# A change to a kernel

A Trainium2 kernel in raw Bass. Each change is traced through the code before it is run; then its result is given, and at the end why.

## The inputs

From the reference program:

~~~python
D_MODEL = 1024
BATCH = 1
SEQ = 256
DEPTH = 1
GRID_W = 64
CTX_LEN = 256
EPS = 1e-6
N_MOD = 6
SGU_WIDTH = 1024
SGU_CHUNK = 128
SGU_GROUPS = 8
SGU_GROUP_DIM = SGU_WIDTH // SGU_GROUPS
GLA_HEADS = 4
GLA_KEY_DIM = D_MODEL // 2
GLA_VAL_DIM = D_MODEL
GLA_HEAD_K = GLA_KEY_DIM // GLA_HEADS
GLA_HEAD_V = GLA_VAL_DIM // GLA_HEADS
GLA_RANK = 16
GLA_GATE_NORMALIZER = 16.0
GLA_CHUNK = 64
D_FF = 2816
CONV_K = 3
IN_SPLITS = (SGU_WIDTH, SGU_WIDTH, GLA_KEY_DIM, GLA_VAL_DIM, D_MODEL, D_MODEL, GLA_KEY_DIM, GLA_VAL_DIM, 2 * GLA_RANK)
D_IN = sum(IN_SPLITS)
OFF_KVG = sum(IN_SPLITS[:6])
DEPTH_2 = 2
N_MIXERS = 2
N_META = 16
GDN_HEADS = 8
GDN_HEAD_DIM = 128
GDN_WIDTH = GDN_HEADS * GDN_HEAD_DIM
GDN_CONV = 4
CHUNK = 64
META_PAD = (-N_META) % CHUNK
SC_WIDTH = D_MODEL
SC_CONV = 3
FFN_CONV = 3
N_LAYERS_A = (DEPTH_2 + 1) // 2
N_LAYERS_B = DEPTH_2 // 2
ALPHA = (2.0 * DEPTH_2) ** 0.25
BETA_INIT = (8.0 * DEPTH_2) ** -0.25
LN_EPS = 1e-5
RMS_EPS = 1e-6
L2_EPS = 1e-6
def setup_inputs(seed=0):
    out = dict(first_inputs(seed))
    for name, value in second_inputs(seed + 1).items():
        if name != "x":
            out[name + "_2"] = value
    return out
def setup_inputs(seed=0):
    import zlib
    import numpy as np
    out = dict(_drawn_inputs(seed))
    spreads = {}
    factors = {'c_ctx': 3.712,
     'b_ada': 4.296,
     'sgu_ln_g': 7.745,
     'sgu_ln_b': 64.0,
     'sgu_b': 3.903,
     'gla_b2': 8.0,
     'gla_norm_g': 4.202,
     'ffn_conv_b': 8.0,
     'a_norm_2': 22.965}
    for name, (base, spread) in spreads.items():
        noise = np.random.default_rng([zlib.crc32(name.encode()), seed]).standard_normal(out[name].shape)
        drawn = base * np.exp(spread * noise) if base else spread * noise
        out[name] = __import__('jax').numpy.asarray(drawn.astype(out[name].dtype))
    for name, factor in factors.items():
        out[name] = (out[name] * factor).astype(out[name].dtype)
    return out
~~~

## The kernel

This version passes the check below. Parts that the changes do not touch are left out, as marked.

~~~python
from contextlib import ExitStack
import numpy as np
import concourse.bass as bass
from concourse import mybir
F32 = mybir.dt.float32
F32R = mybir.dt.float32r
I32 = mybir.dt.int32
ALU = mybir.AluOpType
ACT = mybir.ActivationFunctionType
ds = bass.ds
P = 128
D = 1024
KD = D // P
N1 = 256
META = 16
N2 = META + N1
FF = 2816
KF = FF // P
HG, DK, DV = 4, 128, 256
RANK = 16
GC = 64
GRID = 64
HN = 8
ALPHA = 4.0 ** 0.25
SLOTS = 4
UB = 8
CHUNKS = [(0, 128), (128, 128), (256, 16)]
# ... lines 28 to 53 left out
LOG2P = 7
def bass_two_blocks(nc, a, out):
    ctx = ExitStack()
    with ctx:
        base = nc.sbuf_base + (-nc.sbuf_base) % 64
        where = [base]
        def at(name, shape, offset, dt=F32):
            return nc.alloc_sbuf_tensor_at(name, shape, dt, offset=offset)
# ... lines 62 to 71 left out
        area_a = where[0]
        a_hi = sb("a_hi", [P, KD, 2 * N1], F32R)
        a_lo = sb("a_lo", [P, KD, 2 * N1], F32R)
        ident = sb("ident", [P, P])
        averages = sb("averages", [P, 4, P])
        over_d, over_dv, over_dh, ones = (averages[:, i] for i in range(4))
        levels = sb("levels", [P, LOG2P + 1, P])
# ... lines 79 to 86 left out
        eps6 = sb("eps6", [P, 2])
# ... lines 88 to 99 left out
        area_s = where[0]
        sq = sb("sq", [P, KD, N2])
        arena = where[0]
# ... lines 103 to 157 left out
        gbuf = at("gbuf", [P, 2, N2], off + 6528)
        gfull = at("gfull", [P, 2, N2], off + 8704)
        ucv = at("ucv", [P, KD, N2], arena)
        pbuf = at("pbuf", [P, 2, N2], off + 8704)
# ... lines 162 to 170 stand in the diff
        s2 = at("s2", [P, HN, P], arena + 60928)
        sel = at("sel", [HN, HN, P], arena + 65024)
        tok = at("tok", [HN, 10, N2], arena + 69120)
        tokm = at("tokm", [HN, N2], arena + 80000)
        toks = at("toks", [P, 3, 5, HN], arena + 81088)
# ... lines 176 to 178 left out
        wba = at("wba", [P, KD, 2 * HN], arena + 81728)
        pick = at("pick", [P, HN, HN], arena + 82240)
        cb = []
        for c, (_, cn) in enumerate(CHUNKS):
            B = {}
            if c < 2:
# ... lines 185 to 192 stand in the diff
                B["kbeg"] = at("kbeg2", [P, HN, P], area_s)
                B["vb"] = at("vb2", [P, HN, P], area_s + 4096)
                for i, n in enumerate(("mt", "qkd", "tt", "uu", "ml0", "ml1", "dd")):
                    B[n] = at(f"{n}_2", [P, HN, cn], area_c + 512 * i)
                B["yy"] = at("yy2", [P, HN, cn // 2], area_c + 3584)
            cb.append(B)
        vnew2 = at("vnew2", [P, HN, P], area_x)
        banks = [ctx.enter_context(nc.psum_tensor(f"bank{i}", [P, 512], F32)) for i in range(8)]
        def sems(names):
            return [sem(n) for n in names.split()]
        landed = [sem(f"landed{i}") for i in range(SLOTS)]
        hi_ready, lo_ready, unit_used, banks_free = sems("hi_ready lo_ready unit_used banks_free")
        first_in, small_in, w2_in, c_in, ctx_in, x_in, wlr_in = sems("first_in small_in w2_in c_in ctx_in x_in wlr_in")
        sgu_in, h_in, gdn_in, fills = sems("sgu_in h_in gdn_in fills")
        ada_in = sems("ada_in0 ada_in1")
        row_in = sems("row_in0 row_in1 row_in2 row_in3 row_in4 row_in5")
        modrow_ready, mod_flipped = sems("modrow_ready mod_flipped")
        ada_done, mod_taken, gain_ready, row_used, csil_ready, masks_ready = sems(
            "ada_done mod_taken gain_ready row_used csil_ready masks_ready")
        full_ready, xr_ready = sems("full_ready xr_ready")
        act_seq, dve_seq = sems("act_seq dve_seq")
        sq_ready, ms_ready, std_ready, mean_ready, cent_ready, normed = sems(
            "sq_ready ms_ready std_ready mean_ready cent_ready normed")
        split_hi, split_ready = sems("split_hi split_ready")
        w2_ready, w2_split, wlr_ready, wlr_rest, lr_hi, sc_clear = sems("w2_ready w2_split wlr_ready wlr_rest lr_hi sc_clear")
        lr_done, lr_ready, z_done, t_ready, log_ready, decay_ready = sems(
            "lr_done lr_ready z_done t_ready log_ready decay_ready")
        vs_var, vs_std, vn_ready, sgu_done, mixed_used, gated = sems("vs_var vs_std vn_ready sgu_done mixed_used gated")
        diff_ready, exps_ready, kd_ready, ks_ready, qk_ready = sems("diff_ready exps_ready kd_ready ks_ready qk_ready")
        kt_done, kt_ready, sc_done, sc_ready, o_done, o_taken, up_done, st0_ready, st1_ready = sems(
            "kt_done kt_ready sc_done sc_ready o_done o_taken up_done st0_ready st1_ready")
        osq_ready, oms_done, ostd_ready, ob_ready, merged = sems("osq_ready oms_done ostd_ready ob_ready merged")
        conv_seq, conv_done, act_done, glu_done, g_rounded, g_ready = sems(
            "conv_seq conv_done act_done glu_done g_rounded g_ready")
        p_used, u_seq = sems("p_used u_seq")
        conv4_seq, conv4_done, conv4_act = sems("conv4_seq conv4_done conv4_act")
# ... lines 229 to 242 stand in the diff
        whole = (a_hi, a_lo)
        half0 = (a_hi[:, :, 0:N1], a_lo[:, :, 0:N1])
        half1 = (a_hi[:, :, N1:], a_lo[:, :, N1:])
        def out_of(name):
            return TILE0[name] + TILES_OF[name] + 4
# ... lines 248 to 253 stand in the diff
        vnews = [cb[0]["ml0"], cb[1]["ml0"], vnew2]
        def octet(bs, cols, rows):
            per = HN // len(bs)
            return [(slice(per * i, per * i + per),
                     banks[b][0:rows, 0:per * cols].rearrange("p (h m) -> p h m", h=per)) for i, b in enumerate(bs)]
        def quad(bank, cols, rows=None):
# ... lines 260 to 262 left out
        def _(sp):
# ... lines 264 to 288 left out
            u0 = 0
            for name, parts in STREAMS:
# ... lines 291 to 361 left out
                if first * 4 < n:
                    with sp.Fori(first, n // 4) as it:
                        for s in range(SLOTS):
                            sp.wait_ge(lo_ready, it * 4 + (u0 + s - 3))
# ... lines 366 to 372 left out
        def _(pool):
            pool.memset(zeros[:], 0.0).then_inc(fills, 1)
            pool.memset(eps6[:, 0:1], 1e-6).then_inc(fills, 1)
            pool.memset(eps6[:, 1:2], 1e-5).then_inc(fills, 1)
            pool.sem_inc(banks_free, SLOTS)
            pool.sem_inc(u_seq, 2)
            pool.sem_inc(p_used, 2)
# ... lines 380 to 389 left out
            pool.wait_ge(fills, 4)
            for i in range(3):
                for d in range(2):
# ... lines 393 to 409 stand in the diff
                    pool.wait_ge(y_done, STEP[lv - 2, c] + 1)
                pool.tensor_tensor(cb[c][f"ml{lv % 2}"][0:cn], cb[c]["mt"][0:cn],
                                   levels[0:cn, lv, 0:cn].unsqueeze(1).broadcast_to([cn, HN, cn]), ALU.mult) \
# ... lines 413 to 415 left out
        def _(pe):
            mm = nc.tensor.matmul
            def three(dst, pairs):
                n = 0
                last = 3 * len(pairs) - 1
# ... lines 421 to 425 left out
            def gather(to, t):
                bank, src, n, ready, base = to
# ... lines 428 to 431 left out
            def gather_last(to, done):
                bank, src, n, ready, base = to
# ... lines 434 to 437 left out
            def lin(name, n, ops, split=None, to=None, its=None, tiles=None):
                u0, t0 = UNIT0[name], TILE0[name]
                if to:
                    gather_first(to)
                def tile(it, s):
                    pe.wait_ge(lo_ready, it * 4 + (u0 + s + 1))
                    pe.wait_ge(banks_free, it * 4 + (t0 + s + 1))
                    m = 0
                    for k in range(KD):
                        if s == 0 and split is not None:
                            pe.wait_ge(split_ready, 8 * split + k + 1)
                        for w_, x_ in ((w_hi, ops[0]), (w_hi, ops[1]), (w_lo, ops[0])):
                            ins = mm(banks[s][:, 0:n], w_[:, s, k], x_[:, k, 0:n], start=(m == 0), stop=(m == 3 * KD - 1))
                            m += 1
                    ins.then_inc(unit_used, 1)
                    if to and s >= 2:
                        for i in ((0, 1), (2,))[s - 2]:
                            gather(to, it * 4 + i)
                if tiles:
                    for t in range(*tiles):
                        tile(t // SLOTS, t % SLOTS)
                    return
                with pe.Fori(*(its or (0, TILES_OF[name] // 4))) as it:
                    for s in range(SLOTS):
                        tile(it, s)
            def lin_tokens(name, tiles, pair=None):
                u0, t0 = UNIT0[name], TILE0[name]
                def two(it, s):
                    pe.wait_ge(lo_ready, it * 4 + (u0 + s + 2))
                    pe.wait_ge(banks_free, it * 4 + (t0 + s + 2))
                    for t in range(tiles):
                        dst = banks[s + t * 2 // tiles][:, 256 * (t % (tiles // 2)):][:, 0:256] \
                            .rearrange("p (u m) -> p u m", u=2)
                        tk = slice(t * P, t * P + P)
# ... lines 472 to 484 left out
            def down(i, n, to):
                name = f"down{i}"
                u0, t0 = UNIT0[name], TILE0[name]
# ... lines 488 to 599 left out
            def outputs():
# ... lines 601 to 603 left out
                for blk in range(2):
                    for hh in range(HG):
                        for half in range(2):
                            c0, col = ((hh % 2) * 2 + half) * P, hh * DV + half * P
# ... lines 608 to 661 left out
            lin("a_in", N2, whole, S_H, its=(0, 6))
            pe.wait_ge(gdn_in, 96)
            for j in range(2):
                for k in range(KD):
# ... lines 666 to 715 stand in the diff
                    for i in range(heads.stop - heads.start):
                        ins = nc.tensor.transpose(dst[:, i], cb[c][src][0:cn, heads.start + i], ident[0:cn, 0:cn])
                ins.then_inc(dst_sem, 1)
            def wait_flip(n):
# ... lines 720 to 726 stand in the diff
                before = {c: STEP[lv - 1, c] if lv > 1 else None for c in now}
                for c in now:
                    cn, B, i = CHUNKS[c][1], cb[c], STEP[lv, c]
# ... lines 730 to 739 left out
                for c in now:
                    cn, B, i = CHUNKS[c][1], cb[c], STEP[lv, c]
# ... lines 742 to 752 left out
            def w_t(c):
                cn, B = CHUNKS[c][1], cb[c]
# ... lines 755 to 761 left out
            for c, (c0, cn) in enumerate(CHUNKS):
                B, tk = cb[c], slice(c0, c0 + cn)
# ... lines 764 to 767 left out
                for heads, dst in octet((0, 1), P, cn):
                    for i in range(4):
                        hh = heads.start + i
                        ins = mm(dst[:, i], B["uu"][0:cn, hh], B["vb"][0:cn, hh], start=True, stop=(c == 0))
                        if c:
                            ins = mm(dst[:, i], B["tt"][:, hh], s2[:, hh], start=False, stop=True)
# ... lines 774 to 779 stand in the diff
                    pe.wait_ge(ov_taken, c)
                if c < 2:
                    for heads, dst in octet((6, 7), P, P):
                        for i in range(4):
                            hh = heads.start + i
                            ins = mm(dst[:, i], B["kdc"][0:cn, hh], vnew[0:cn, hh], start=True, stop=True)
                for heads, dst in octet((2, 3), cn, P):
                    for i in range(4):
                        hh = heads.start + i
                        ins = mm(dst[:, i], vnew[0:cn, hh], B["qkd"][0:cn, hh], start=True, stop=(c == 0))
# ... lines 790 to 804 stand in the diff
            down(1, N2, mean("down1"))
            ln_norm(LN0 + 1)
            lin("b_cx", N2, whole, S_LN1)
            lin("b_b", N2, whole)
            lin("b_out", N2, (u_hi, u_lo), S_U, mean("b_out"))
# ... lines 810 to 814 left out
        def _(act):
            act_n = [0]
            def link(ins):
                act_n[0] += 1
                ins.then_inc(act_seq, 1)
                act.wait_ge(act_seq, act_n[0])
            def fn(out_, in_, f, **kw):
                return nc.scalar.activation(out_, in_, f, **kw)
            def round_unit(u, s):
                act.wait_ge(landed[s], u * 4 + 16 - 4 * s)
                fn(w_hi[:, s], w_raw[:, s], ACT.Copy).then_inc(hi_ready, 1)
            def lin(name, evac, its=None, after=None):
                u0 = UNIT0[name]
                with act.Fori(*(its or (0, TILES_OF[name] // 4))) as it:
                    for s in range(SLOTS):
                        act.wait_ge(unit_used, it * 4 + (u0 + s + 1))
                        if evac is not None:
                            evac(it * 4 + s, s)
                        round_unit(it * 4 + (u0 + s + 4), s)
                        if after is not None:
                            after(it * 4 + s)
            def down(i, after=None):
                u0 = UNIT0[f"down{i}"]
# ... lines 838 to 852 left out
            def split(i, dst, src, ready, count, shift=None):
                for k in range(KD):
                    act.wait_ge(ready, count + k + 1)
                    if shift is None:
                        ins = fn(dst[:, k], src[:, k], ACT.Copy)
                    else:
                        ins = fn(dst[:, k], src[:, k], ACT.Identity, bias=shift(k))
                    ins.then_inc(split_hi, 1)
            def a_of(n):
                return a_hi[:, :, 0:n]
# ... lines 863 to 869 left out
            def root(i, n, e):
                act.wait_ge(ms_ready, i + 1)
                c0, bank = (N1, 4) if i == RMS_CTX else (0, 5)
# ... lines 873 to 913 left out
            def units(name, evac, a_, b_):
                u0 = UNIT0[name]
                for u in range(a_, b_):
                    act.wait_ge(unit_used, u0 + u + 1)
                    evac(u, u % SLOTS)
                    round_unit(u0 + u + 4, u % SLOTS)
# ... lines 920 to 1002 left out
            for b in range(2):
                act.wait_ge(oms_done, b + 1)
                fn(orstd[:, 2 * b:2 * b + 2], banks[4 + b][:, :].rearrange("p (h t) -> p h t", h=2), ACT.Sqrt,
                   bias=eps6[:, 0:1]).then_inc(ostd_ready, 1)
# ... lines 1007 to 1020 left out
            def ffn(i, n, f, w_center, bias):
                name = f"up{i}"
                u0, j0 = UNIT0[name], KF * i
# ... lines 1024 to 1027 left out
                def tiles(it, first):
# ... lines 1029 to 1057 left out
            u0 = UNIT0["a_in"]
            def qkv_tiles(it, first):
                for s in range(SLOTS):
                    act.wait_ge(unit_used, it * 4 + (u0 + s + 1))
                    if not first:
                        act.wait_ge(conv4_act, it * 4 + (s - 3))
                    fn(conva[:, s], banks[s][:, 0:N2], ACT.Copy)
                    fn(convc[:, s], banks[s][:, 0:N2], ACT.Copy, scale=pv[:, ds(it * 4 + (PV["a_conv"] + 3 * 24 + s), 1)]) \
                        .then_inc(banks_free, 1)
                    round_unit(it * 4 + (u0 + s + 4), s)
            def qkv_activate(it):
                for s in range(SLOTS):
                    act.wait_ge(conv4_done, it * 4 + (s + 1))
                    fn(qkv[:, ds(it * 4 + s, 1)], convc[:, s].unsqueeze(1), ACT.Silu).then_inc(conv4_act, 1)
            nc.scalar.preload_act_table(ACT.Silu)
            qkv_tiles(0, True)
# ... lines 1074 to 1083 stand in the diff
            fn(tok[:, 1], banks[7][0:HN, 0:N2], ACT.Identity, bias=hb[:, 1:2]).then_inc(tok_act, 1)
            fn(hb[:, 2:3], hb[:, 0:1], ACT.Exp).then_inc(tok_act, 1)
            act.wait_ge(tok_act, 2)
# ... lines 1087 to 1114 stand in the diff
                heads, src = octet(INV[c][1], cn, cn)[0]
                fn(cb[c][dst][0:cn, heads], src, ACT.Copy).then_inc(u_ready_act, 1)
            for c in range(3):
                flipped(c, "tt", c)
            for lv in range(1, LOG2P):
                now = [c for c in range(3) if (lv, c) in STEP]
                for c in now:
                    cn = CHUNKS[c][1]
                    act.wait_ge(y_done, STEP[lv, c] + 1)
                    _, src = octet((INV[c][0],), cn // 2, cn)[0]
# ... lines 1125 to 1130 stand in the diff
                fn(vnews[c][0:cn, heads], src, ACT.Copy).then_inc(vnew_act, 1)
                if c < 2:
                    cn1 = CHUNKS[c + 1][1]
                    act.wait_ge(wt_done, c + 1)
# ... lines 1135 to 1149 stand in the diff
                    act.wait_ge(cent_ready, 8 * (i - LN0) + k + 1)
                    fn(sq[:, k], h[:, k], ACT.Square).then_inc(sq_ready, 1)
                root(i, N2, 1)
            ln(LN0)
# ... lines 1154 to 1158 left out
            u0 = UNIT0["b_cx"]
            with act.Fori(0, 4) as it:
                for s in range(SLOTS):
                    act.wait_ge(unit_used, it * 4 + (u0 + s + 1))
                    act.wait_ge(p_used, it * 2 + (s // 2 + 1))
                    fn((abuf if s % 2 == 0 else vbuf)[:, s // 2], banks[s][:, 0:N2], ACT.Copy).then_inc(banks_free, 1)
                    round_unit(it * 4 + (u0 + s + 4), s)
            def round_u(t):
                act.wait_ge(banks_free, t + (TILE0["b_b"] + 5))
                fn(u_hi[:, ds(t, 1)], ucv[:, ds(t, 1)], ACT.Copy).then_inc(split_hi, 1)
# ... lines 1169 to 1177 left out
        def _(dve):
            v = nc.vector
            dve_n = [0]
            def link(ins):
                dve_n[0] += 1
                ins.then_inc(dve_seq, 1)
                dve.wait_ge(dve_seq, dve_n[0])
            def lanes(ap, k):
                return ap.unsqueeze(1).broadcast_to([ap.shape[0], k, ap.shape[-1]])
            def col(name, i):
                return pv[:, PV[name] + i:PV[name] + i + 1]
            def remainder(i, k, ops, src, shift=None):
                dve.wait_ge(split_hi, k + (8 * i + 1))
                tile = ds(k, 1)
                hi, lo = ops[0][:, tile].bitcast(F32), ops[1][:, tile]
                if shift is None:
                    ins = v.tensor_tensor(lo, src, hi, ALU.subtract)
                else:
                    ins = v.scalar_tensor_tensor(lo, src, shift, hi, ALU.add, ALU.subtract)
                ins.then_inc(split_ready, 1)
            def whole_of(n):
                return (a_hi[:, :, 0:n], a_lo[:, :, 0:n])
# ... lines 1200 to 1238 left out
            mid, last = slice(2 * RANK, 4 * RANK), slice(4 * RANK, 6 * RANK)
# ... lines 1240 to 1389 left out
            def lin(name, take):
                u0 = UNIT0[name]
                with dve.Fori(0, TILES_OF[name] // 4) as it:
                    for s in range(SLOTS):
                        dve.wait_ge(unit_used, it * 4 + (u0 + s + 1))
                        take(it * 4 + s, s)
# ... lines 1396 to 1423 left out
            def ffn(i, n, taps):
                t0, j0, nt = TILE0[f"up{i}"], KF * i, len(taps)
                c0 = conv_links[0]
# ... lines 1427 to 1467 left out
            with dve.Fori(0, 6) as it:
                for m in range(3):
                    for s in range(SLOTS):
                        if m == 0:
                            dve.wait_ge(banks_free, it * 4 + (t0 + s + 5))
# ... lines 1473 to 1486 left out
            for ci, (c0, cn) in enumerate(CHUNKS):
                ins = v.tensor_copy(glast[:, ci:ci + 1], tok[:, 1, c0 + cn - 1:c0 + cn])
            link(ins)
            for ci, (c0, cn) in enumerate(CHUNKS):
                ins = v.tensor_scalar(tok[:, 3, c0:c0 + cn], tok[:, 1, c0:c0 + cn], glast[:, ci:ci + 1], -1.0,
# ... lines 1492 to 1550 stand in the diff
                cn = CHUNKS[c][1]
                dve.wait_ge(ut_done, n_ + 1)
                heads, src = octet(INV[c][1], cn, cn)[1]
                v.tensor_copy(cb[c][dst][0:cn, heads], src).then_inc(u_ready_dve, 1)
            for c in range(3):
                flipped(c, "tt", c)
            for lv in range(1, LOG2P):
                now = [c for c in range(3) if (lv, c) in STEP]
                for c in now:
                    cn = CHUNKS[c][1]
                    dve.wait_ge(ty_done, STEP[lv, c] + 1)
                    _, src = octet((INV[c][0],), cn // 2, cn)[0]
                    tt = firsts(cb[c]["tt"][0:cn], lv)
                    v.tensor_tensor(tt, tt, src.rearrange("p h (n b) -> p h n b", b=2 ** lv), ALU.subtract) \
# ... lines 1565 to 1570 stand in the diff
                v.tensor_copy(vnews[c][0:cn, heads], src).then_inc(vnew_dve, 1)
                if c == 2:
                    break
# ... lines 1574 to 1577 left out
                else:
                    decay = glb[:, :, c:c + 1].broadcast_to([P, HN, P])
                    link(v.tensor_tensor(s2[:], s2[:], decay, ALU.mult))
# ... lines 1581 to 1597 stand in the diff
            def ln(i, split, gains, shifts, first):
                j = i - LN0
                dve.wait_ge(mean_ready, j + 1)
                for k in range(KD):
                    v.tensor_tensor(h[:, k], h[:, k], banks[4][:, 0:N2], ALU.subtract).then_inc(cent_ready, 1)
# ... lines 1603 to 1621 left out
            with dve.Fori(0, 4) as it:
                for p in range(2):
                    dve.wait_ge(banks_free, it * 4 + (t0 + 2 * p + 6))
# ... lines 1625 to 1659 left out
def _layout(i):
# ... lines 1661 to 1664 left out
    tiles = {"w_u": 8, "w_vs": 8, "w_q": 4, "w_r": 8, "w_ga": 8, "w_gb": 8, "w_k": 4, "w_v": 8}
# ... lines 1666 to 1668 left out
    pair = [t for j in range(KF) for t in (j, KF + j)]
    parts["up0"] = _units(f(i["ffn_w_up"])[0], pair)
    a_in = f(i["a_w_in_2"])[0]
# ... lines 1672 to 1729 left out
~~~

## The check

Each version is built for the chip and then run in the instruction-level simulator with its race detector on. The run must end, and the outputs must be finite and agree with the reference within bounds. A version can fail by a data race, a semaphore race, a deadlock, NaN or inf, wrong values, a read of memory that it has not written, or a refusal by the build. The simulator fills memory that was never written with NaN and refuses most reads of bytes that still belong to an earlier tile. The race detector takes semaphore waits and drains, with what follows from them, as order. Queue order serves between TensorE's matmuls and transposes, except in the row-tile case below; on another engine it does not order a compute instruction's write after an earlier compute instruction's read, whatever the distance. It also counts as data races, when nothing orders them, two engines on one PSUM bank and 32-partition quadrant, reads included; two matmuls from different row tiles of one tiling mode into one bank and quadrant; and two Pool instructions in which different Q7 cores both read or both write the same 16 partitions, the cores being counted from each operand's start partition. A wait on an engine's compute instruction covers its earlier compute instructions. Most reads of SBUF or PSUM bytes last written under another tensor's name are refused, padding included.

## Change 1, to the kernel above

~~~diff
--- before.py
+++ after.py
@@ -162,9 +162,10 @@
         u_hi = at("u_hi", [P, KD, N2], arena + 8704, F32R)
         u_lo = at("u_lo", [P, KD, N2], arena + 17408, F32R)
         qkv = at("qkv", [P, 24, N2], arena)
-        kb = at("kb", [P, HN, N2], arena + 26112)
+        ksq = at("ksq", [P, HN, N2], arena + 26112)
         qg = at("qg", [P, HN, N2], arena + 34816)
         sz = at("sz", [P, HN, N2], arena + 43520)
+        osq2 = at("osq2", [P, HN, N2], arena)
         convc = at("convc", [P, 4, N2], arena + 43520)
         on = at("on", [P, HN, N2], arena + 52224)
         conva = at("conva", [P, 4, N2], arena + 52224)
@@ -185,8 +186,9 @@
                 for i, n in enumerate(("kbeg", "kdc", "vb", "mt")):
                     B[n] = at(f"{n}{c}", [P, HN, P], area_a + 16384 * c + 4096 * i)
                 B["qkd"] = at(f"qkd{c}", [P, HN, P], area_x + 4096 * c)
-                for i, n in enumerate(("tt", "uu", "ml0", "ml1")):
-                    B[n] = at(f"{n}_{c}", [P, HN, P], arena + 16384 * c + 4096 * i)
+                for i, n in enumerate(("tt", "ml0", "ml1")):
+                    B[n] = at(f"{n}_{c}", [P, HN, P], arena + 12288 * c + 4096 * i)
+                B["uu"] = at(f"uu_{c}", [P, HN, P], arena + 26112 + 4096 * c)
                 B["dd"] = at(f"dd{c}", [P, HN, P], arena + 52224 + 4096 * c)
                 B["yy"] = at(f"yy{c}", [P, HN, P // 2], arena + 52224 + 2048 * c)
             else:
@@ -229,14 +231,14 @@
         ba_done, tok_act, gcum_ready, tok_ready, tokx_done, toks_ready = sems(
             "ba_done tok_act gcum_ready tok_ready tokx_done toks_ready")
         qsq_ready, qss_done, qstd_ready, bc_done, bc_used = sems("qsq_ready qss_done qstd_ready bc_done bc_used")
-        pre_done, pre_used, dcy_used, dcy_exp, mt_ready, uu_init = sems(
-            "pre_done pre_used dcy_used dcy_exp mt_ready uu_init")
+        pre_done, pre_used, dcy_exp, vb_ready, uu_pool, uu_dve = sems(
+            "pre_done pre_used dcy_exp vb_ready uu_pool uu_dve")
         ml_ready, y_done, y_ready, ty_done, ty_used, ut_done = sems("ml_ready y_done y_ready ty_done ty_used ut_done")
         u_ready_act, u_ready_dve, vnew_act, vnew_dve = sems("u_ready_act u_ready_dve vnew_act vnew_dve")
         wt_done, wt_ready, vn_done, ov_done, ov_taken, s2_ready = sems(
             "wt_done wt_ready vn_done ov_done ov_taken s2_ready")
-        onorm_sq, onorm_done, onorm_std, onorm_r, ob2_done, on_used, sz_ready = sems(
-            "onorm_sq onorm_done onorm_std onorm_r ob2_done on_used sz_ready")
+        onorm_sq, onorm_done, onorm_ms, onorm_std, onorm_r, ob2_done, on_used, sz_ready = sems(
+            "onorm_sq onorm_done onorm_ms onorm_std onorm_r ob2_done on_used sz_ready")
         out_ready, stored = sems("out_ready stored")
         RMS_CTX, RMS_X, RMS_F, RMS_END, LN0 = 0, 1, 2, 3, 4
         S_X, S_GU, S_O, S_MERGED, S_F, S_H, S_ON, S_LN0, S_LN1, S_U, S_LN2 = range(11)
@@ -248,6 +250,10 @@
         STEPS = [(lv, c) for lv in range(1, LOG2P) for c, (_, cn) in enumerate(CHUNKS) if 2 ** lv < cn]
         STEP = {step: i for i, step in enumerate(STEPS)}
         FLIPS = list(range(len(CHUNKS))) + [c for _, c in STEPS]
+        G_ROWS, K_TOK, K_K, K_Q, V_TOK = range(5)
+        def stage_banks(c, stage):
+            b = 4 + 2 * ((5 * c + stage) % 2)
+            return (b, b + 1)
         INV = [(0, (1, 2)), (3, (4, 5)), (6, (7,))]
         def firsts(ap, lv):
             return ap.rearrange("p h (n two b) -> p h n two b", two=2, b=2 ** lv)[:, :, :, 0]
@@ -393,17 +399,13 @@
                     r0 = 2 * RANK * i + RANK * d
                     pool.dma_start(w2[r0:r0 + RANK, d], a["gla_w2"][d]).then_inc(w2_in, 16)
             remainders(SLOTS, ahead)
-            for c, (_, cn) in enumerate(CHUNKS):
-                B = cb[c]
-                uu, mt = B["uu"][0:cn], B["mt"][0:cn]
-                pool.wait_ge(mt_ready, c + 1)
-                if c < 2:
-                    pool.wait_ge(pre_used, 15)
-                pool.tensor_tensor(uu, mt, levels[0:cn, 0, 0:cn].unsqueeze(1).broadcast_to([cn, HN, cn]), ALU.mult) \
-                    .then_inc(uu_init, 1)
-                pool.wait_ge(uu_init, 2 * c + 1)
-                pool.tensor_tensor(uu, ident[0:cn, 0:cn].unsqueeze(1).broadcast_to([cn, HN, cn]), uu, ALU.subtract) \
-                    .then_inc(uu_init, 1)
+            uu, mt = cb[0]["uu"][:], cb[0]["mt"][:]
+            pool.wait_ge(pre_used, K_K + 1)
+            pool.tensor_tensor(uu, mt, levels[:, 0].unsqueeze(1).broadcast_to([P, HN, P]), ALU.mult).then_inc(uu_pool, 1)
+            pool.wait_ge(uu_pool, 1)
+            pool.tensor_tensor(uu, ident[:].unsqueeze(1).broadcast_to([P, HN, P]), uu, ALU.subtract).then_inc(uu_pool, 1)
+            pool.wait_ge(pre_used, 12)
+            pool.wait_ge(vb_ready, 3)
             for i, (lv, c) in enumerate(STEPS):
                 cn = CHUNKS[c][1]
                 if lv > 2:
@@ -666,50 +668,56 @@
                     ins = mm(banks[6 + j][0:HN, 0:N2], wba[:, k, j * HN:(j + 1) * HN], h[:, k],
                              start=(k == 0), stop=(k == KD - 1))
                 ins.then_inc(ba_done, 1)
-            lin("a_in", N2, whole, its=(6, 8))
-            pe.wait_ge(qsq_ready, 2)
-            for j, src in enumerate((sq, kb)):
+            def head_rows(bank, src, n0, n1, done):
                 for hh in range(HN):
-                    ins = mm(banks[4 + j][0:HN, 0:N2], pick[:, hh], src[:, hh], start=(hh == 0), stop=(hh == HN - 1))
-                ins.then_inc(qss_done, 1)
+                    ins = mm(banks[bank][0:HN, n0:n1], pick[:, hh], src[:, hh, n0:n1], start=(hh == 0), stop=(hh == HN - 1))
+                ins.then_inc(done, 1)
+            pe.wait_ge(qsq_ready, 1)
+            head_rows(4, ksq, 0, N2, qss_done)
+            lin("a_in", N2, whole, tiles=(24, 28))
             pe.wait_ge(tok_ready, 1)
             for ci, (c0, cn) in enumerate(CHUNKS):
-                for j, r in enumerate((0, 1, 4, 3, 7)):
+                for j, r in enumerate((7, 1, 2, 3, 8)):
                     ins = nc.tensor.transpose(banks[6][0:cn, (5 * ci + j) * HN:(5 * ci + j + 1) * HN],
                                               tok[:, r, c0:c0 + cn], ident[0:HN, 0:HN])
             ins.then_inc(tokx_done, 1)
             for hh in range(HN):
                 ins = mm(banks[7][:, 3 * hh:3 * hh + 3], sel[:, hh], glast[:, 0:3], start=True, stop=True)
             ins.then_inc(tokx_done, 1)
-            for i in range(3 * HN):
-                j, hh = divmod(i, HN)
-                if i >= 4:
-                    pe.wait_ge(bc_used, i - 3)
-                mm(banks[i % 4][:, 0:N2], sel[:, hh], tok[:, (9, 8, 6)[j]], start=True, stop=True).then_inc(bc_done, 1)
-            pe.wait_ge(toks_ready, 2)
-            n = 0
-            for ci, (c0, cn) in enumerate(CHUNKS):
+            pe.wait_ge(qsq_ready, 2)
+            head_rows(5, sq, 0, N2, qss_done)
+            for hh in range(HN):
+                if hh < 4:
+                    pe.wait_ge(*((qstd_ready, 1), (qstd_ready, 2), (toks_ready, 1), (toks_ready, 2))[hh])
+                else:
+                    pe.wait_ge(bc_used, hh - 3)
+                mm(banks[4 + hh % 4][:, 0:N2], sel[:, hh], tok[:, 2], start=True, stop=True).then_inc(bc_done, 1)
+            pe.wait_ge(bc_used, HN)
+            for c, (c0, cn) in enumerate(CHUNKS):
                 tk = slice(c0, c0 + cn)
                 for stage in range(5):
-                    if n < 4:
-                        pe.wait_ge(bc_used, 24)
-                    else:
-                        pe.wait_ge(pre_used, n - 3)
-                    pair = (2 * (n % 4), 2 * (n % 4) + 1)
-                    width = P if stage in (1, 2) else cn
-                    for heads, dst in octet(pair, width, cn):
+                    if 5 * c + stage >= 2:
+                        last_c, last = divmod(5 * c + stage - 2, 5)
+                        if last == V_TOK:
+                            pe.wait_ge(vb_ready, last_c + 1)
+                        else:
+                            pe.wait_ge(pre_used, 4 * last_c + last + 1)
+                    for heads, dst in octet(stage_banks(c, stage), P if stage in (K_TOK, V_TOK) else cn, cn):
                         for i in range(4):
                             hh = heads.start + i
-                            if stage == 0:
+                            if stage == G_ROWS:
                                 ins = mm(dst[:, i], sel[:, hh, 0:cn], tok[:, 1, tk], start=True, stop=True)
-                            elif stage in (1, 2):
-                                ins = nc.tensor.transpose(dst[:, i], qkv[:, 8 * stage + hh, tk], ident[:])
+                            elif stage in (K_TOK, V_TOK):
+                                ins = nc.tensor.transpose(dst[:, i], qkv[:, (8 if stage == K_TOK else 16) + hh, tk], ident[:])
                             else:
-                                src = kb if stage == 3 else qkv
-                                ins = mm(dst[:, i], qkv[:, 8 + hh, tk], src[:, hh, tk], start=True, stop=True)
+                                ins = mm(dst[:, i], qkv[:, 8 + hh, tk], qkv[:, (8 if stage == K_K else 0) + hh, tk],
+                                         start=True, stop=True)
                     ins.then_inc(pre_done, 1)
-                    n += 1
-            pe.wait_ge(pre_used, 15)
+                    if c == 0 and stage < 4:
+                        lin("a_in", N2, whole, tiles=(28 + stage, 29 + stage))
+            pe.wait_ge(pre_used, 12)
+            pe.wait_ge(vb_ready, 3)
+            pe.wait_ge(banks_free, out_of("a_in"))
             def flip(c, src, dst_sem):
                 cn = CHUNKS[c][1]
                 for heads, dst in octet(INV[c][1], cn, cn):
@@ -720,7 +728,10 @@
                 pe.wait_ge(u_ready_act, n + 1)
                 pe.wait_ge(u_ready_dve, sum(c < 2 for c in FLIPS[:n + 1]))
             for c in range(3):
-                pe.wait_ge(uu_init, 2 * c + 2)
+                if c == 0:
+                    pe.wait_ge(uu_pool, 2)
+                else:
+                    pe.wait_ge(uu_dve, 2 * c)
                 flip(c, "uu", ut_done)
             for lv in range(1, LOG2P):
                 now = [c for c in range(3) if (lv, c) in STEP]
@@ -774,6 +785,9 @@
                 ins.then_inc(vn_done, 1)
                 if c < 2:
                     w_t(c + 1)
+                if c == 2:
+                    pe.wait_ge(onorm_sq, 2)
+                    head_rows(4, osq2, 0, N1, onorm_done)
                 pe.wait_ge(vnew_act, c + 1)
                 pe.wait_ge(vnew_dve, c + 1)
                 if c:
@@ -790,15 +804,20 @@
                         if c:
                             ins = mm(dst[:, i], s2[:, hh], qg[:, hh, tk], start=False, stop=True)
                 ins.then_inc(ov_done, 1)
-            pe.wait_ge(onorm_sq, 1)
+            pe.wait_ge(onorm_sq, 3)
+            head_rows(5, osq2, N1, N2, onorm_done)
+            pe.wait_ge(onorm_r, 1)
+            for i in range(4):
+                if i >= 2:
+                    pe.wait_ge(on_used, i - 1)
+                for j in range(2):
+                    ins = mm(banks[6 + i % 2][:, j * N1:(j + 1) * N1], sel[:, 2 * i + j], tok[:, 5, 0:N1], start=True, stop=True)
+                ins.then_inc(ob2_done, 1)
+            pe.wait_ge(onorm_r, 2)
+            pe.wait_ge(ov_taken, 3)
             for hh in range(HN):
-                ins = mm(banks[4][0:HN, 0:N2], pick[:, hh], sq[:, hh], start=(hh == 0), stop=(hh == HN - 1))
-            ins.then_inc(onorm_done, 1)
-            pe.wait_ge(onorm_r, 1)
-            for hh in range(HN):
-                if hh >= 3:
-                    pe.wait_ge(on_used, hh - 2)
-                mm(banks[5 + hh % 3][:, 0:N2], sel[:, hh], tok[:, 5], start=True, stop=True).then_inc(ob2_done, 1)
+                ins = mm(banks[3][:, 16 * hh:16 * hh + 16], sel[:, hh], tok[:, 5, N1:N2], start=True, stop=True)
+            ins.then_inc(ob2_done, 1)
             lin("a_out", N2, whole, S_ON, mean("a_out"))
             ln_norm(LN0)
             lin("up1", N2, whole, S_LN0)
@@ -1074,10 +1093,9 @@
             with act.Fori(1, 6) as it:
                 qkv_activate(it - 1)
                 qkv_tiles(it, False)
+            fn(ksq[:], qkv[:, 8:16], ACT.Square).then_inc(qsq_ready, 1)
             qkv_activate(5)
-            act.wait_ge(conv4_act, 24)
             fn(sq[:], qkv[:, 0:8], ACT.Square).then_inc(qsq_ready, 1)
-            fn(kb[:], qkv[:, 8:16], ACT.Square).then_inc(qsq_ready, 1)
             act.wait_ge(gdn_in, 96)
             act.wait_ge(ba_done, 2)
             fn(tok[:, 0], banks[6][0:HN, 0:N2], ACT.Sigmoid).then_inc(tok_act, 1)
@@ -1087,28 +1105,48 @@
             link(fn(tok[:, 5], tok[:, 1], ACT.Abs))
             link(fn(tok[:, 5], tok[:, 5], ACT.Exp, scale=-1.0))
             fn(tok[:, 5], tok[:, 5], ACT.Ln, bias=1.0).then_inc(tok_act, 1)
+            def evac_z(t, s):
+                fn(sz[:, t - 24], banks[s][:, 0:N2], ACT.Copy).then_inc(banks_free, 1)
+            def length(j):
+                act.wait_ge(qss_done, j + 1)
+                fn(tok[:, 7 - j], banks[4 + j][0:HN, 0:N2], ACT.Sqrt, bias=eps6[0:HN, 0:1]).then_inc(qstd_ready, 1)
+            act.wait_ge(conv4_act, 24)
+            length(0)
+            units("a_in", evac_z, 24, 25)
             act.wait_ge(gcum_ready, 1)
             fn(tok[:, 2], tok[:, 1], ACT.Exp).then_inc(tok_act, 1)
             fn(tok[:, 3], tok[:, 3], ACT.Exp).then_inc(tok_act, 1)
             fn(glast[:, 0:3], glast[:, 0:3], ACT.Exp).then_inc(tok_act, 1)
-            with act.Fori(0, 2) as it:
-                for s in range(SLOTS):
-                    act.wait_ge(unit_used, it * 4 + (u0 + 24 + s + 1))
-                    fn(sz[:, ds(it * 4 + s, 1)], banks[s][:, 0:N2].unsqueeze(1), ACT.Silu).then_inc(banks_free, 1)
-                    round_unit(it * 4 + (u0 + 24 + s + 4), s)
-            for j in range(2):
-                act.wait_ge(qss_done, j + 1)
-                fn(tok[:, 6 + j], banks[4 + j][0:HN, 0:N2], ACT.Sqrt, bias=eps6[0:HN, 0:1]).then_inc(qstd_ready, 1)
+            units("a_in", evac_z, 25, 28)
             act.wait_ge(tokx_done, 2)
             for ci, (c0, cn) in enumerate(CHUNKS):
                 ins = fn(toks[0:cn, ci], banks[6][0:cn, ci * 5 * HN:(ci + 1) * 5 * HN]
                          .rearrange("p (j h) -> p j h", j=5), ACT.Copy)
             ins.then_inc(toks_ready, 1)
             fn(glb[:], banks[7][:, 0:3 * HN].rearrange("p (h c) -> p h c", h=HN), ACT.Copy).then_inc(toks_ready, 1)
+            length(1)
             nc.scalar.preload_act_table(ACT.Exp)
-            for c, (_, cn) in enumerate(CHUNKS):
-                act.wait_ge(dcy_used, c + 1)
+            def decays(c):
+                cn = CHUNKS[c][1]
+                act.wait_ge(pre_used, 4 * c + G_ROWS + 1)
                 fn(cb[c]["dd"][0:cn], cb[c]["dd"][0:cn], ACT.Exp).then_inc(dcy_exp, 1)
+            def values(c):
+                cn = CHUNKS[c][1]
+                act.wait_ge(pre_done, 5 * c + V_TOK + 1)
+                for heads, src in octet(stage_banks(c, V_TOK), P, cn):
+                    for i in range(4):
+                        hh = heads.start + i
+                        ins = fn(cb[c]["vb"][0:cn, hh], src[:, i], ACT.Identity, scale=toks[0:cn, c, 0, hh:hh + 1])
+                ins.then_inc(vb_ready, 1)
+            units("a_in", evac_z, 28, 29)
+            decays(0)
+            units("a_in", evac_z, 29, 32)
+            for c in range(3):
+                if c:
+                    decays(c)
+                values(c)
+            act.wait_ge(banks_free, out_of("a_in"))
+            fn(sz[:], sz[:], ACT.Silu).then_inc(sz_ready, 1)
             def flipped(c, dst, n):
                 cn = CHUNKS[c][1]
                 act.wait_ge(ut_done, n + 1)
@@ -1125,6 +1163,10 @@
                     fn(cb[c]["yy"][0:cn], src, ACT.Copy).then_inc(y_ready, 1)
                 for c in now:
                     flipped(c, "uu", 3 + STEP[lv, c])
+            def norm_root(j, tk):
+                act.wait_ge(onorm_ms, j + 1)
+                fn(tok[:, 5, tk], tok[:, 5, tk], ACT.Sqrt, bias=eps6[0:HN, 0:1], scale=1 / P).then_inc(onorm_std, 1)
+            nc.scalar.preload_act_table(ACT.Sqrt)
             for c, (c0, cn) in enumerate(CHUNKS):
                 act.wait_ge(vn_done, c + 1)
                 heads, src = octet((0, 1), P, cn)[0]
@@ -1135,15 +1177,18 @@
                     for heads, src in octet((4, 5), cn1, P):
                         ins = fn(cb[c + 1]["tt"][:, heads], src, ACT.Copy, scale=-1.0)
                     ins.then_inc(wt_ready, 1)
+                if c == 2:
+                    norm_root(0, slice(0, N1))
                 act.wait_ge(ov_done, c + 1)
                 for heads, src in octet((2, 3), cn, P):
                     ins = fn(on[:, heads, c0:c0 + cn], src, ACT.Copy)
                 ins.then_inc(ov_taken, 1)
-            act.wait_ge(ov_taken, 3)
-            fn(sq[:], on[:], ACT.Square).then_inc(onorm_sq, 1)
-            act.wait_ge(onorm_done, 1)
-            fn(tok[:, 5], banks[4][0:HN, 0:N2], ACT.Sqrt, bias=eps6[0:HN, 0:1], scale=1 / P).then_inc(onorm_std, 1)
-            split(S_ON, a_of(N2), on, on_used, 0)
+                act.wait_ge(ov_taken, c + 1)
+                fn(osq2[:, :, c0:c0 + cn], on[:, :, c0:c0 + cn], ACT.Square).then_inc(onorm_sq, 1)
+            norm_root(1, slice(N1, N2))
+            act.wait_ge(on_used, 5)
+            for k in range(KD):
+                fn(a_hi[:, k, 0:N2], on[:, k], ACT.Copy).then_inc(split_hi, 1)
             lin("a_out", None)
             def ln(i):
                 for k in range(KD):
@@ -1492,59 +1537,56 @@
                                       ALU.subtract, ALU.mult)
             ins.then_inc(gcum_ready, 1)
             dve.wait_ge(tok_act, 7)
-            link(v.tensor_tensor(tok[:, 4], tok[:, 0], tok[:, 2], ALU.mult))
-            dve.wait_ge(qstd_ready, 2)
-            link(v.reciprocal(tok[:, 6:8], tok[:, 6:8]))
-            link(v.tensor_scalar(tok[:, 6], tok[:, 6], 128 ** -0.5, None, ALU.mult))
-            for dst, a_, b_ in ((8, 7, 0), (9, 6, 2), (4, 4, 7), (3, 3, 7)):
-                ins = v.tensor_tensor(tok[:, dst], tok[:, a_], tok[:, b_], ALU.mult)
-            ins.then_inc(tok_ready, 1)
-            for i in range(3 * HN):
-                j, hh = divmod(i, HN)
-                dve.wait_ge(bc_done, i + 1)
-                dst, src = ((qg[:, hh], qkv[:, hh]), (kb[:, hh], qkv[:, 8 + hh]), (qkv[:, hh], qkv[:, hh]))[j]
-                v.tensor_tensor(dst, src, banks[i % 4][:, 0:N2], ALU.mult).then_inc(bc_used, 1)
+            dve.wait_ge(qstd_ready, 1)
+            link(v.reciprocal(tok[:, 8], tok[:, 7]))
+            link(v.tensor_tensor(tok[:, 8], tok[:, 8], tok[:, 8], ALU.mult))
+            link(v.tensor_tensor(tok[:, 8], tok[:, 8], tok[:, 0], ALU.mult))
+            v.tensor_tensor(tok[:, 3], tok[:, 3], tok[:, 8], ALU.mult).then_inc(tok_ready, 1)
+            for hh in range(HN):
+                dve.wait_ge(bc_done, hh + 1)
+                if hh == 0:
+                    dve.wait_ge(conv4_act, 24)
+                v.tensor_tensor(qg[:, hh], qkv[:, hh], banks[4 + hh % 4][:, 0:N2], ALU.mult).then_inc(bc_used, 1)
             dve.wait_ge(toks_ready, 2)
-            n = 0
             for c, (_, cn) in enumerate(CHUNKS):
                 B = cb[c]
-                def per_token(j, heads, n_):
+                dd = B["dd"][0:cn]
+                def staged(stage, width):
+                    dve.wait_ge(pre_done, 5 * c + stage + 1)
+                    return octet(stage_banks(c, stage), width, cn)
+                def each_head(stage):
+                    return [(h0.start + i, src[:, i]) for h0, src in staged(stage, cn) for i in range(4)]
+                def per_token(j, hh):
+                    return toks[0:cn, c, j, hh:hh + 1]
+                def per_tokens(j, heads, n_):
                     return toks[0:cn, c, j, heads].unsqueeze(2).broadcast_to([cn, heads.stop - heads.start, n_])
-                def pair(n_, width):
-                    return octet((2 * (n_ % 4), 2 * (n_ % 4) + 1), width, cn)
-                dd = B["dd"][0:cn]
-                dve.wait_ge(pre_done, n + 1)
-                for heads, src in pair(n, cn):
-                    ins = v.tensor_tensor(dd[:, heads], src, per_token(1, heads, cn), ALU.subtract)
+                for hh, src in each_head(G_ROWS):
+                    ins = v.scalar_tensor_tensor(dd[:, hh], src, per_token(1, hh), levels[0:cn, LOG2P, 0:cn],
+                                                 ALU.subtract, ALU.add)
                 ins.then_inc(pre_used, 1)
-                dve.wait_ge(pre_used, n + 1)
-                v.tensor_tensor(dd, dd, levels[0:cn, LOG2P, 0:cn].unsqueeze(1).broadcast_to([cn, HN, cn]), ALU.add) \
-                    .then_inc(dcy_used, 1)
-                dve.wait_ge(pre_done, n + 2)
-                for heads, src in pair(n + 1, P):
+                for heads, src in staged(K_TOK, P):
                     if c < 2:
-                        v.tensor_tensor(B["kdc"][0:cn, heads], src, per_token(3, heads, P), ALU.mult)
-                    ins = v.tensor_tensor(B["kbeg"][0:cn, heads], src, per_token(2, heads, P), ALU.mult)
-                ins.then_inc(pre_used, 1)
-                dve.wait_ge(pre_done, n + 3)
-                for heads, src in pair(n + 2, P):
-                    ins = v.tensor_tensor(B["vb"][0:cn, heads], src, per_token(0, heads, P), ALU.mult)
+                        v.tensor_tensor(B["kdc"][0:cn, heads], src, per_tokens(3, heads, P), ALU.mult)
+                    ins = v.tensor_tensor(B["kbeg"][0:cn, heads], src, per_tokens(2, heads, P), ALU.mult)
                 ins.then_inc(pre_used, 1)
                 dve.wait_ge(dcy_exp, c + 1)
-                link(v.tensor_tensor(dd, dd, per_token(4, slice(0, HN), cn), ALU.mult))
-                dve.wait_ge(pre_done, n + 4)
-                for heads, src in pair(n + 3, cn):
-                    ins = v.tensor_tensor(B["mt"][0:cn, heads], src, dd[:, heads], ALU.mult)
-                ins.then_inc(mt_ready, 1)
-                dve.wait_ge(mt_ready, c + 1)
-                dve.sem_inc(pre_used, 1)
-                dve.wait_ge(pre_done, n + 5)
-                for heads, src in pair(n + 4, cn):
-                    ins = v.tensor_tensor(B["qkd"][0:cn, heads], src, dd[:, heads], ALU.mult)
-                ins.then_inc(pre_used, 1)
-                n += 5
-            dve.wait_ge(banks_free, out_of("a_in"))
-            v.tensor_scalar(sz[:], sz[:], col("a_norm", 0), None, ALU.mult).then_inc(sz_ready, 1)
+                for stage, dst in ((K_K, "mt"), (K_Q, "qkd")):
+                    for hh, src in each_head(stage):
+                        ins = v.scalar_tensor_tensor(B[dst][0:cn, hh], src, per_token(4, hh), dd[:, hh], ALU.mult, ALU.mult)
+                    ins.then_inc(pre_used, 1)
+            for c in (1, 2):
+                cn = CHUNKS[c][1]
+                uu, mt = cb[c]["uu"][0:cn], cb[c]["mt"][0:cn]
+                dve.wait_ge(pre_used, 4 * c + K_K + 1)
+                v.tensor_tensor(uu, mt, levels[0:cn, 0, 0:cn].unsqueeze(1).broadcast_to([cn, HN, cn]), ALU.mult) \
+                    .then_inc(uu_dve, 1)
+                dve.wait_ge(uu_dve, 2 * c - 1)
+                v.tensor_tensor(uu, ident[0:cn, 0:cn].unsqueeze(1).broadcast_to([cn, HN, cn]), uu, ALU.subtract) \
+                    .then_inc(uu_dve, 1)
+            dve.wait_ge(qstd_ready, 2)
+            link(v.reciprocal(tok[:, 6], tok[:, 6]))
+            link(v.tensor_scalar(tok[:, 6], tok[:, 6], 128 ** -0.5, None, ALU.mult))
+            link(v.tensor_tensor(tok[:, 9], tok[:, 6], tok[:, 6], ALU.mult))
             def flipped(c, dst, n_):
                 if c == 2:
                     return
@@ -1565,6 +1607,10 @@
                         .then_inc(ty_used, 1)
                 for c in now:
                     flipped(c, "uu", 3 + STEP[lv, c])
+            def gated_outputs(chunks, tk):
+                dve.wait_ge(onorm_sq, chunks)
+                dve.wait_ge(sz_ready, 1)
+                link(v.scalar_tensor_tensor(on[:, :, tk], on[:, :, tk], col("a_norm", 0), sz[:, :, tk], ALU.mult, ALU.mult))
             for c, (_, cn) in enumerate(CHUNKS):
                 dve.wait_ge(vn_done, c + 1)
                 heads, src = octet((0, 1), P, cn)[1]
@@ -1581,17 +1627,27 @@
                     for heads, src in octet((6, 7), P, P):
                         ins = v.tensor_tensor(s2[:, heads], s2[:, heads], src, ALU.add)
                 ins.then_inc(s2_ready, 1)
-            dve.wait_ge(onorm_sq, 1)
-            dve.wait_ge(sz_ready, 1)
-            link(v.tensor_tensor(on[:], on[:], sz[:], ALU.mult))
-            dve.wait_ge(onorm_std, 1)
-            v.reciprocal(tok[:, 5], tok[:, 5]).then_inc(onorm_r, 1)
-            for hh in range(HN):
-                dve.wait_ge(ob2_done, hh + 1)
-                v.tensor_tensor(on[:, hh], on[:, hh], banks[5 + hh % 3][:, 0:N2], ALU.mult).then_inc(on_used, 1)
-                if hh:
-                    remainder(S_ON, hh - 1, whole_of(N2), on[:, hh - 1:hh])
-            remainder(S_ON, HN - 1, whole_of(N2), on[:, HN - 1:])
+                if c == 1:
+                    gated_outputs(2, slice(0, N1))
+            def factor(j, tk):
+                dve.wait_ge(onorm_done, j + 1)
+                v.tensor_tensor(tok[:, 5, tk], banks[4 + j][0:HN, tk], tok[:, 9, tk], ALU.mult).then_inc(onorm_ms, 1)
+                dve.wait_ge(onorm_std, j + 1)
+                link(v.reciprocal(tok[:, 5, tk], tok[:, 5, tk]))
+                v.tensor_tensor(tok[:, 5, tk], tok[:, 5, tk], tok[:, 6, tk], ALU.mult).then_inc(onorm_r, 1)
+            factor(0, slice(0, N1))
+            factor(1, slice(N1, N2))
+            gated_outputs(3, slice(N1, N2))
+            for i in range(4):
+                dve.wait_ge(ob2_done, i + 1)
+                two = on[:, 2 * i:2 * i + 2, 0:N1]
+                v.tensor_tensor(two, two, banks[6 + i % 2][:, :].rearrange("p (h t) -> p h t", h=2), ALU.mult) \
+                    .then_inc(on_used, 1)
+            dve.wait_ge(ob2_done, 5)
+            v.tensor_tensor(on[:, :, N1:], on[:, :, N1:], banks[3][:, 0:HN * 16].rearrange("p (h t) -> p h t", h=HN),
+                            ALU.mult).then_inc(on_used, 1)
+            for k in range(KD):
+                remainder(S_ON, k, whole_of(N2), on[:, k:k + 1])
             def add_to_h(t, s):
                 v.scalar_tensor_tensor(h[:, ds(t, 1)], h[:, ds(t, 1)], ALPHA, banks[s][:, 0:N2].unsqueeze(1), ALU.mult,
                                        ALU.add).then_inc(banks_free, 1)
~~~

### Trace

1. Inventory, in the diff's order.
 - Tensors: `kb` becomes `ksq` (arena+26112). `osq2` is new at arena+0. `tt`, `ml0`, `ml1` are packed at arena+12288*c, and `uu` moves to arena+26112+4096*c.
 - Semaphores: `vb_ready`, `uu_pool`, `uu_dve` and `onorm_ms` come in; `dcy_used`, `mt_ready` and `uu_init` go.
 - `stage_banks` gives (4,5) or (6,7) in turn.
 - Pool: only chunk 0's `uu` is started there.
 - PE: `head_rows`; a_in tiles 24 to 27 early; tiles 28 to 31 between chunk 0's stages; two-part output sums.
 - ACT: `ksq`, `evac_z`, `length`, `decays`, `values`, one Silu over `sz`, per-chunk squares.
 - DVE: new scale rows, per-head fused operations, `uu` for chunks 1 and 2, `gated_outputs`, `factor`.

2. Sizes. N2 = 272, so a row of eight heads is 8*272*4 = 8704 bytes. `qkv` spans arena 0 to 26112, `ksq` 26112 to 34816, `qg` to 43520, `sz` to 52224, `on` to 60928. `uu_0` is 26112 to 30208 and `uu_1` 30208 to 34304, both inside `ksq`. Does Pool write `uu_0` too early? It waits `pre_used` 3. DVE raises that after `pre_done` 3, and PE raised `pre_done` 3 after `head_rows(4, ksq, ...)`. The `ksq` reads are over.

3. Is the algebra still right? With l the key length, row 8 is beta/l². `mt[i,j]` is now k_i·k_j·exp(G_j-G_i)·beta_i/l_i², which is the old matrix conjugated by diag(beta/l). That asks for values scaled by l (toks 0 = row 7), keys scaled by exp G (toks 2 = row 2), and `kdc` by exp(last-G)·beta/l² (toks 3). `qkd` takes beta_i/l_i² (toks 4). The rows `(7, 1, 2, 3, 8)` are these. The query factor comes back as row 9 = row 6² inside the root and as row 6 after it. The values agree.

4. Can the start of the gating part stall? ACT squares `qkv[:, 8:16]` after `qkv_tiles(5)`, whose last wait is `conv4_act` 5*4+0 = 20, past the 16 needed. PE then sums `ksq` in bank 4 and runs tile 24. ACT does `length(0)` and unit 24, DVE gets `qstd_ready` 1 and `tok_act` 7 and raises `tok_ready`. PE tiles 25 to 27 have weights rounded four units ahead. `toks_ready` follows `tokx_done` 2, and `length(1)` follows PE's `head_rows(5, sq, ...)`. No cycle. Bank reuse by the broadcasts: bank 4 after `qstd_ready` 1, bank 5 after `qstd_ready` 2, bank 6 after `toks_ready` 1, bank 7 after `toks_ready` 2.

5. Stage trips. n = 0 is G_ROWS in banks 4,5; n = 1 is K_TOK in 6,7; n = 2 waits `pre_used` 1; n = 3 waits `pre_used` 2; n = 4 waits `pre_used` 3; n = 6 has last = V_TOK and waits `vb_ready` 1. A middle trip, n = 7: divmod(5,5) = (1,0), so `pre_used` 5. The last, n = 14: divmod(12,5) = (2,2), so 4*2+2+1 = 11. Lin tiles use banks 0 to 3, the stages 4 to 7, so PSUM does not conflict.

6. What SBUF does the interleaved `lin("a_in", N2, whole, tiles=(28 + stage, 29 + stage))` read? `whole` is `(a_hi, a_lo)`, and the product reads `x_[:, k, 0:n]` for k = 0..7. `area_a = where[0]` stands directly before `a_hi = sb("a_hi", [P, KD, 2 * N1], F32R)`, so `a_hi` takes area_a+0 to 16384 and `a_lo` the next 16384. Per k the stride is 2048 bytes, of which 1088 are read. The body of `sb` is left out, but the 16384*c step in the chunk buffers matches this layout.

7. What else lives there? `B[n] = at(f"{n}{c}", [P, HN, P], area_a + 16384 * c + 4096 * i)` for kbeg, kdc, vb, mt. So `kbeg0` is area_a+0 to 4096 (k = 0,1 of `a_hi`), `kdc0` 4096 to 8192 (k = 2,3), `vb0` k = 4,5 and `mt0` k = 6,7. The removed `lin("a_in", N2, whole, its=(6, 8))` finished all reads of `a_hi` before any stage. Now tiles 28 to 31 follow stages 0 to 3.

8. Is there a wait between the two? PE order: G_ROWS (`pre_done` 1), tile 28, K_TOK (`pre_done` 2), tile 29, K_K (`pre_done` 3), tile 30, K_Q (`pre_done` 4), tile 31, V_TOK. DVE in chunk 0 waits `pre_done` 2, then writes `B["kdc"]` and `B["kbeg"]`. `pre_done` 2 covers tile 28 but not tile 29. Tile 29 waits only `lo_ready` and `banks_free`; neither follows or precedes DVE's `kdc0` and `kbeg0` writes. DVE's other waits there, `toks_ready` 2 and `bc_done` 8, were met earlier. Nothing orders tile 29's reads of `a_hi[:, 2]` or `a_hi[:, 0]` with these writes. That is a data race between PE and DVE. The engines are independent processors and only semaphores order them, as the Trainium skill's "Trainium Architecture — The Big Picture" says.

9. Later trips. Tile 30 lies after `pre_done` 3, and DVE writes `mt0` on `pre_done` 3, so k = 6,7 race too. Stage K_Q waits `pre_used` 2, so tile 31 always reads `a_hi[:, 0]` after `kbeg0` replaced it: a read of bytes under another name, with wrong z values behind it. Tile 29 is earlier. In time, DVE has finished G_ROWS during tile 28's 24 matmuls or soon after, so `kdc0` is written while tile 29 streams.

10. Remaining places. `osq2` 0 to 8704 covers `tt_0`, `ml0_0` (vnew 0) and the head of `ml1_0`. ACT writes it after `ov_done` 1, past PE's last read of vnew 0. `tt_1` starts at 12288. `head_rows(4, osq2, 0, N1, ...)` waits `onorm_sq` 2, behind ACT's `wt_ready` 2 evacuation of banks 4,5. `norm_root(0)` needs DVE's `factor(0)`, which needs only `onorm_done` 1 and DVE's loop end at c = 2; `vnew_act` 3 is already given, so no cycle. `sq` is read before DVE's `kbeg2` and ACT's `vb2`. `sz` over `convc` is held by `conv4_act` 24.

11. Weighing. The missing order between tile 29's reads of `a_hi` and DVE's writes of `kdc0`/`kbeg0` exists on every schedule and is met before tile 31's certain stale-name read. The forecast is a data race; the rival report is the refused read of `a_hi` bytes now belonging to `kbeg0` or `kdc0`.

Verdict before the run: it fails with a data race (chance of passing: 4 in 100).

### Result

The version failed with a data race.

~~~text
RaceCondition: Single-core race (core 0)
WRITE(kdc0_156) without proper synchronization with prior op READ(a_hi_52) which is PE instruction #4768, but this WRITE is only synchronized with PE instructions through #4761.
Prior Instruction I-3929 :  PE Matmult out=[dt.float32@bank1_set:[[512, 128], [1, 272]]] in=[dt.float32r@a_hi_52_set+1024:[[4096, 128], [1, 272]], dt.float32r@w_hi_50_set+1280:[[4096, 128], [1, 128]]] start_tensor_calc=False stop_tensor_calc=False tile_size=(128, 128) tile_position=(0, 0) 
Current Instruction I-10137 : DVE TensorTensor wait:S[pre_done]>=2 out=[dt.float32@kdc0_156_set:[[1024, 128], [1, 512]]] in=[dt.float32@bank6_set:[[512, 128], [1, 512]], dt.float32@toks_149_set+24:[[120, 128], [1, 4], [0, 128]]] op=AluOpType.mult 
~~~

## Trying a fix

Step 8 found it: bank1 is tile 29, `a_hi` offset 1024 is k = 2, and `pre_done` 2 covers PE only through #4761, not #4768. All four tiles must precede `pre_done` 2; making DVE wait instead deadlocks, because K_Q needs `pre_used` 2.

~~~diff
--- before.py
+++ after.py
@@ -714,6 +714,6 @@
                                          start=True, stop=True)
                     ins.then_inc(pre_done, 1)
-                    if c == 0 and stage < 4:
-                        lin("a_in", N2, whole, tiles=(28 + stage, 29 + stage))
+                    if c == 0 and stage == G_ROWS:
+                        lin("a_in", N2, whole, tiles=(28, 32))
             pe.wait_ge(pre_used, 12)
             pe.wait_ge(vb_ready, 3)
~~~

Tiles 28 to 31 now follow G_ROWS and precede K_TOK, so `pre_done` 2, 3 and 5 cover every `a_hi` read before `kdc0`, `kbeg0`, `mt0` and `vb0` are written. Units 24 to 27 supply weights and banks; `decays(0)` needs only G_ROWS, issued before tile 28, so no cycle appears. The unit counts stay the same. The remaining risk is a later fault among the new aliases, such as `osq2`, that this race hid. Chance of passing: 83 in 100.

The patched version passed the check.

The run confirms the cure: each `a_hi` read of tiles 28 to 31 now comes before `pre_done` 2. "All four tiles must precede `pre_done` 2" is too strict: while `kbeg0` and `kdc0` stand in `area_a`, some wait of DVE ahead of their writes has to cover tile 31. The deadlock that the try names holds for the order of change 1, where tile 31 follows K_Q. With tile 31 moved ahead of K_Q, a DVE wait on `unit_used` through tile 31 would order the reads too; that was not run. Given up is the interleaving of tiles 29 to 31 with K_TOK, K_K and K_Q. The new aliases, `osq2` among them, raised no second fault. The patched version was not run on a chip.

## Why change 1 failed

The rule comes from the message and the code: a semaphore wait orders only the PE work issued up to its increment. Before the change `lin("a_in", N2, whole, its=(6, 8))` ended ahead of all stages, so each stage's `pre_done` also covered the `a_hi` reads.

A chip would be harmed: engines order only by semaphores, and tile 31, behind `pre_used` 2, always takes `kbeg0`'s bytes as `a_hi`.

The trace in hindsight. The forecast was right. Steps 7 and 8 decided it, and the message names the pair of accesses that step 8 gives for `kdc0`. Step 6 inferred the layout with the body of `sb` left out; the overlap that the message shows bears it out. Step 9's timing, that `kdc0` is written "while tile 29 streams", was a guess. Its `mt0` race and the stale read by tile 31 were not run, but follow from the printed waits; the patched version has neither, since tiles 28 to 31 come before K_TOK.

To carry over. When matmul tiles are moved in between stages whose results land in buffers aliased onto the matmul's operand, check for each aliased write that some wait its engine has already passed, directly or through another engine, covers the last tile reading those bytes, not just the stage that feeds the write.
